# A change to a kernel

A Trainium2 kernel in Tile. Each change is traced through the code before it is run; then its result is given, and at the end why.

## The inputs

From the reference program:

~~~python
D_MODEL = 1024
BATCH = 1
SEQ = 128
DEPTH = 2
DEC_BATCH = 1
DEC_SEQ = 256
PAST_LEN = 128
GRID_W = 64
N_BRANCH = 4
BRANCH_W = 256
RET_HEADS = 4
RET_DK = 64
RET_DV = 64
S5_GROUPS = 16
S5_GROUP_CH = 16
S5_STATE = 64
GLA_HEADS = 4
GLA_DK = 32
GLA_DV = 64
GLA_RANK = 16
GLA_TAU = 16.0
NA_HEADS = 4
NA_DH = 64
NA_WIN_H = 8
NA_WIN_W = 16
D_FF = 4 * D_MODEL
CHUNK = 64
QBLOCK = 128
ROPE_BASE = 10000.0
EPS = 1e-6
IN_SIZES = (RET_HEADS * RET_DK, RET_HEADS * RET_DK, RET_HEADS * RET_DV, RET_HEADS * RET_DV,
            S5_GROUPS * S5_GROUP_CH,
            GLA_HEADS * GLA_DK, GLA_HEADS * GLA_DK, GLA_HEADS * GLA_DV, GLA_HEADS * GLA_DV, 2 * GLA_RANK,
            NA_HEADS * NA_DH, NA_HEADS * NA_DH, NA_HEADS * NA_DH)
D_IN = sum(IN_SIZES)
kernel_name = 'hybrid_diffusion_gated_branch_step'
_first_inputs = setup_inputs
_narrow_inputs = setup_inputs
~~~

The reference program's inputs, by name, type and shape:

~~~text
x_prompt: float32 [1, 128, 1024]
x_sample: float32 [1, 256, 1024]
c: float32 [1, 1024]
cache_na_k: float32 [1, 2, 128, 4, 64]
cache_na_v: float32 [1, 2, 128, 4, 64]
state_ret: float32 [1, 2, 2, 4, 64, 64]
state_s5: float32 [1, 2, 2, 16, 64, 2]
state_gla: float32 [1, 2, 2, 4, 32, 64]
c_ctx: float32 [1024]
w_ada: float32 [2, 1024, 6144]
b_ada: float32 [2, 6144]
g_norm: float32 [2, 4, 1024]
w_in: float32 [2, 1024, 2848]
ret_log_decay: float32 [2, 2, 4]
ret_gn: float32 [2, 256]
s5_lambda_re: float32 [2, 2, 16, 64]
s5_lambda_im: float32 [2, 2, 16, 64]
s5_log_dt: float32 [2, 2, 16]
s5_b_re: float32 [2, 2, 16, 64, 16]
s5_b_im: float32 [2, 2, 16, 64, 16]
s5_c_re: float32 [2, 2, 16, 16, 64]
s5_c_im: float32 [2, 2, 16, 16, 64]
s5_d: float32 [2, 256]
s5_w_glu: float32 [2, 256, 512]
s5_b_glu: float32 [2, 512]
gla_w_gate: float32 [2, 2, 16, 128]
gla_b_gate: float32 [2, 2, 128]
gla_gn: float32 [2, 256]
na_rpb: float32 [2, 4, 15, 31]
w_branch: float32 [2, 4, 256, 1024]
w_merge: float32 [2, 1024, 4096]
b_merge: float32 [2, 4096]
w_out: float32 [2, 1024, 1024]
w_mlp1: float32 [2, 1024, 4096]
w_mlp2: float32 [2, 4096, 1024]
~~~

## The kernel

This version passes the check below. Parts that the changes do not touch are left out, as marked.

~~~python
import math
from contextlib import ExitStack, contextmanager, nullcontext
from itertools import chain
import numpy as np
import concourse.bacc as bacc
import concourse.bass as bass
from concourse import bass_utils, mybir
from concourse.tile import TileContext
F32 = mybir.dt.float32
F32R = mybir.dt.float32r
I32 = mybir.dt.int32
U8 = mybir.dt.uint8
AF = mybir.ActivationFunctionType
ALU = mybir.AluOpType
ADD, SUB, MUL = ALU.add, ALU.subtract, ALU.mult
D = 1024
NCTX = 128
NLAT = 256
T = NCTX + NLAT
DEPTH = 2
KT = D // 128
EPS = 1e-6
G = 16
NB = T // 8
GRID_W = 64
_OFF = np.cumsum([0, 256, 256, 256, 256, 256, 128, 128, 256, 256, 32, 256, 256, 256])
O_RQ, O_RK, O_RV, O_RG, O_SU, O_GQ, O_GK, O_GV, O_GG, O_GLR, O_NQ, O_NK, O_NV = [int(o) for o in _OFF[:13]]
PR_BG, PR_SET, PR_NORM = 150, 60, 400
GAIN2 = 20
TAIL = 5
NH = 32
NW = 3
NPRE = 3
NRAW = 3
# ... lines 35 to 37 left out
NA_RATE = 2
FOUR = ([((0, 1, 2), (k,)) for k in range(3)] + [((3,), range(3))] + [(range(4), (k,)) for k in range(3, 6)]
        + [((b,), (6, 7)) for b in range(4)])
C_GN, C_BADA, C_BMRG, C_BGLU, C_RGN, C_GGN, C_GB, C_RLC, C_RLB = 0, 32, 80, 112, 116, 118, 120, 122, 126
NCOL = 134
class Kernel:
    def __init__(self, ctx, tc, d):
        self.tc, self.nc, self.d = tc, tc.nc, d
        ent = ctx.enter_context
        self.sb = ent(tc.tile_pool(name="sb", bufs=1))
        self.ps = ent(tc.tile_pool(name="ps", bufs=1, space=bass.MemoryType.PSUM))
# ... lines 49 to 52 left out
        self.after = {}
        self.behind = None
        self.tables = []
        self.extra = []
        self.nraw = NRAW
        self.jobs = []
        self.out = [None] * 4
    def tile(self, tag, shape, dt=F32, bufs=1):
        self.n += 1
        return self.sb.tile(list(shape), dt, tag=tag, name=f"{tag}_{self.n}", bufs=bufs)
    def c1(self, shape=(128, T), dt=F32):
        return self.tile("c1", shape, dt, 4)
    def c3(self, shape, dt=F32):
        return self.tile("c3", shape, dt, 3)
    def g1(self, shape=(128, T), dt=F32):
        return self.tile("g1", shape, dt, 2)
    def g3(self, shape, dt=F32):
        return self.tile("g3", shape, dt, 3)
    def r3(self, shape, dt=F32):
        return self.tile("r3", shape, dt, 2)
    def mid(self, shape, dt=F32):
        return self.tile("mid", shape, dt, 3)
    def sm(self, shape, dt=F32):
        return self.tile("sm", shape, dt, 7)
    def few(self, n, dt=F32):
        return self.tile("few", [128, n], dt, 9)
    def row(self, tag, dt=F32, shape=(128, 8, T)):
        return self.tile(tag, shape, dt, 1)
    def psum(self, tag, shape, bufs):
        self.n += 1
        return self.ps.tile(list(shape), F32, tag=tag, name=f"{tag}_{self.n}", bufs=bufs)
    def mmps(self, n=T, p=128):
        return self.psum("mm", [p, n], 3)
    def xps(self, n=512, p=128):
        return self.psum("mx", [p, n], 3)
    def yps(self, n=512, p=128):
        return self.psum("my", [p, n], 2)
    def split(self, hi, lo, src):
        self.nc.scalar.copy(hi, src)
        self.nc.vector.tensor_tensor(lo, src, hi.bitcast(F32), op=SUB)
    def prefetch(self, n):
        nc = self.nc
        while len(self.loaded) < n and (self.stream or self.raws):
            self.load_raw()
            self.high()
            self.low()
    def high(self):
        self.load_raw()
        raw = self.raws.pop(0)
        cols = raw.shape[-1]
        if self.extra:
            wh, wl = self.extra.pop(0)
        else:
            wh = self.tile("wh", [128, 1024], F32R, NW)
            wl = self.tile("wl", [128, 1024], F32R, NW)
# ... lines 108 to 111 left out
    def spare_w(self):
        return [self.r3([128, 1024], F32R) for _ in range(2)]
    def low(self):
        wh, wl, raw = self.half
        cols = raw.shape[-1]
        self.nc.vector.tensor_tensor(wl[:, :cols], raw, wh[:, :cols].bitcast(F32), op=SUB)
        self.loaded.append((wh, wl))
        self.load_raw()
    def load_raw(self):
        while self.stream and len(self.raws) < self.nraw:
            ap = self.stream.pop(0)
            raw = self.tile("wf", [128, 1024], bufs=NRAW)[:, :ap.shape[-1]]
            self.nc.sync.dma_start(raw, ap)
            self.raws.append(raw)
    def next_w(self, jobs=True):
        self.prefetch(NPRE)
        if jobs:
            self.step()
        return self.loaded.pop(0)
    def start(self, job, rate=1, later=0):
        self.jobs.append([job, rate, later])
        return job
    def thin(self, job, of, pieces):
        for n in range(1 << 30):
            if n * pieces // of != (n + 1) * pieces // of and next(job, self) is self:
                return
            yield
    def piece(self, j):
        with self.background(j[2]) if j[2] else nullcontext():
            more = next(j[0], self) is not self
        if not more:
            self.jobs.remove(j)
        return more
    def step(self):
        for j in list(self.jobs):
            for _ in range(j[1]):
                if not self.piece(j):
                    break
    def finish(self, *jobs):
        while any(not jobs or j[0] in jobs for j in self.jobs):
            for j in list(self.jobs):
                if not jobs or j[0] in jobs:
                    self.piece(j)
    def mm3(self, out, lh, ll, rh, rl, start, stop):
        mm = self.nc.tensor.matmul
        mm(out, lh, rh, start=start, stop=False)
        mm(out, lh, rl, start=False, stop=False)
        mm(out, ll, rh, start=False, stop=stop)
    def gemm_a(self, out, xs, start=True, stop=True, m=128):
        wh, wl = self.next_w()
        for k, (xh, xl) in enumerate(xs):
            self.mm3(out, wh[:, k * m:(k + 1) * m], wl[:, k * m:(k + 1) * m], xh, xl,
                     start and k == 0, stop and k == len(xs) - 1)
    def gemm_first(self, xs, ordered=True):
        ps = [self.mmps(), self.mmps(), self.mmps(), self.xps()[:, 0:T]]
        mm = self.nc.tensor.matmul
        x, xs, w = [], iter(xs), None
        for bs, ks in FOUR:
            n, last = len(self.traced()), self.traced()[-1]
            while len(x) <= max(ks):
                x.append(next(xs))
            if not w:
                self.prefetch(len(self.loaded) + len(self.extra))
                w = [self.loaded.pop(0) for _ in ps]
                for _ in w:
                    self.step()
            for low in range(2):
                for k in ks:
                    for p, (wh, wl) in [(ps[b], w[b]) for b in bs]:
                        ws = slice(k * 128, (k + 1) * 128)
                        if low:
                            mm(p, wh[:, ws], x[k][1], start=False, stop=k == KT - 1)
                        else:
                            mm(p, wh[:, ws], x[k][0], start=k == 0, stop=False)
                            mm(p, wl[:, ws], x[k][0], start=False, stop=False)
            if ordered and len(bs) == 1 and max(ks) == KT - 1 and bs[0]:
                for i in self.traced()[n:]:
                    self.no_sync(i, last.name)
        return ps
    def acc(self):
        b = [[self.yps(), self.yps()], [self.mmps(512), self.xps()], [self.mmps(512), self.mmps(512)]]
        return b[::-1]
    def rows(self, acc, i, half, x, w, start, stop):
        cs, ws = slice(i * 128, (i + 1) * 128), slice(half * 512, (half + 1) * 512)
        self.mm3(acc[i][half], x[0][:, cs], x[1][:, cs], w[0][:, ws], w[1][:, ws], start, stop)
    def gemm_rows(self, acc, x, start):
        w = self.next_w()
        for i in (2, 1, 0) if start else range(3):
            for half in range(2):
                self.rows(acc, i, half, x, w, start, False)
    def boundary(self, acc, xs, room, residual, norm):
        self.extra += [(room[i], room[i + 1]) for i in range(0, len(room), 2)]
        self.prefetch(TAIL)
        w = [self.loaded.pop(0) for _ in range(TAIL)]
        junk = self.mid([128, 512])
        if norm:
            self.extra += [self.spare_w(), [self.mid([128, 1024], F32R) for _ in range(2)]]
        def tail(i, half, ns=range(TAIL)):
            for n in ns:
                self.rows(acc, i, half, xs[n], w[n], False, n == TAIL - 1)
        def split(bs, cs, ks):
            for low in range(2):
                for b in bs:
                    wh, wl = self.loaded[b]
                    for k in ks:
                        ws = slice(k * 128, (k + 1) * 128)
                        o, xh, xl = ps[b][:, cs], self.hh[:, k, cs], self.hl[:, k, cs]
                        if low:
                            self.nc.tensor.matmul(o, wh[:, ws], xl, start=False, stop=k == KT - 1)
                        else:
                            self.nc.tensor.matmul(o, wh[:, ws], xh, start=k == 0, stop=False)
                            self.nc.tensor.matmul(o, wl[:, ws], xh, start=False, stop=False)
        def do(steps, n=1):
            for _ in range(n):
                next(steps)
        with self.in_order(), self.first():
            R = [residual(i, junk) for i in range(3)]
# ... lines 229 to 235 left out
            N = [self.normed(i, norm) for i in range(3)]
            tail(0, 0), tail(0, 1)
            do(R[0])
            self.prefetch(1)
            do(R[0], 3)
            tail(1, 0), tail(1, 1)
# ... lines 242 to 252 left out
            do(N[1])
            tail(2, 1, range(3, TAIL))
            do(N[1])
            do(N[0])
            do(N[1], 4)
            do(R[2])
            ps = [self.mmps(), self.mmps(), self.mmps(), self.xps()[:, 0:T]]
            a, b, lo, hi = slice(0, 256), slice(256, T), range(4), range(4, KT)
            split((0, 1), a, lo)
            split((0, 1), a, hi)
            self.prefetch(3)
            do(R[2])
            split((2,), a, range(KT))
            do(R[2], 2)
            self.prefetch(4)
            do(N[2])
            split((3,), a, range(KT))
            do(N[2], 4)
            for ks in (lo, hi):
# ... lines 272 to 276 left out
    def load(self, tag, name, shape, dt=F32, eng=None):
        t = self.tile(tag, shape, dt)
        (eng or self.nc.gpsimd).dma_start(t, self.d[name])
        return t
    def constants(self):
        nc = self.nc
        self.ident = self.load("ident", "c_ident", [128, 128], eng=nc.sync)
        self.negh = self.tile("negh", [128, 12])
        nc.vector.memset(self.negh, -0.5)
    def constants_late(self):
        nc = self.nc
        self.cent = self.load("cent", "c_cent", [128, 128], eng=nc.sync)
        self.perm = self.load("perm", "c_perm", [128, 128], eng=nc.sync)
        self.bones = self.load("bones", "c_bones", [128, 2], eng=nc.sync)
        gm = self.mid([128, 5, 32])
        nc.sync.dma_start(gm, self.d["c_gmask"])
        self.gmask = self.tile("gmask", [128, 5, 32], U8)
        nc.scalar.copy(self.gmask, gm)
# ... lines 295 to 311 left out
    def cmul(self, eng, ore, oim, are, aim, bre, bim, shape, tmp, conj=False):
        p, q = tmp(shape), tmp(shape)
        eng.tensor_tensor(ore, are, bre, op=MUL)
        eng.tensor_tensor(p, aim, bim, op=MUL)
        eng.tensor_tensor(oim, are, bim, op=MUL)
        eng.tensor_tensor(q, aim, bre, op=MUL)
        eng.tensor_tensor(ore, ore, p, op=ADD if conj else SUB)
        eng.tensor_tensor(oim, oim, q, op=SUB if conj else ADD)
    def s5_setup(self):
# ... lines 321 to 373 left out
        coef = self.tile("s5coef", [128, 2, n])
# ... lines 375 to 382 left out
        mu = self.tile("s5mu", [128, 2, 2, n])
# ... lines 384 to 387 left out
        pw = self.tile("s5pw", [128, 2, n, 9])
        pv = self.tile("s5pv", [128, 2, n, 8])
# ... lines 390 to 399 left out
    def s5_part(self, l, c):
        a, dr = divmod(c, 2)
        o = dr * 8 + 2 * a
        return slice(o, o + 2), slice(l * 16 + o, l * 16 + o + 2)
# ... lines 404 to 443 left out
    def s5_readout(self, l, bc, bbd):
        nc, d = self.nc, self.d
        dg = self.tile("dg", [128, 2, 16])
# ... lines 447 to 449 left out
        for c in range(9):
            if c < 8:
# ... lines 452 to 455 left out
                self.cmul(nc.gpsimd, w[:, 0], w[:, 1],
                          bc[:, 1, 0, dp].unsqueeze(2).to_broadcast(sh), bc[:, 1, 1, dp].unsqueeze(2).to_broadcast(sh),
                          self.s5_pw[:, 0, ldp].unsqueeze(3).to_broadcast(sh),
                          self.s5_pw[:, 1, ldp].unsqueeze(3).to_broadcast(sh), sh, self.g1, conj=True)
                nc.sync.dma_start(d["s5_w"][l, a, :, :, dr], w[:, :, :, 1 - dr:9 - dr].rearrange("p r j a h -> p r j (a h)"))
            if prev is not None:
# ... lines 462 to 482 left out
    def silu_c(self):
        nc = self.nc
        self.cb = [self.tile("fa", [128, D]), self.tile("fb", [128, 1536])[:, 0:D]]
        for g in range(2):
            cb, th = self.cb[g], self.mid([128, D])
            nc.sync.dma_start(cb, self.d["c2"][g:g + 1, :].to_broadcast([128, D]))
            nc.scalar.activation(th, cb, AF.Tanh, scale=0.5)
            nc.vector.scalar_tensor_tensor(cb, th, 1.0, cb, op0=ADD, op1=MUL)
    def layer_cols(self, l):
        cols = self.tile("cols", [128, NCOL], bufs=2)
        self.nc.sync.dma_start(cols, self.d["cols"][l])
        mod = self.tile("mod", [128, 48, 2], bufs=2)
        return cols, mod
# ... lines 496 to 508 left out
    def ada_load(self, t):
        ws = []
        for n in (2 * t, 2 * t + 1):
            if n < 12 and n % 3 == 0:
                self.w_rows = self.row("r" + "ABCD"[n // 3], shape=(128, 3, 4, 2, 128))
            w = self.w_rows[:, n % 3] if n < 12 else (self.r3 if n < 14 else self.mid)([128, 4, 2, 128])
            self.nc.sync.dma_start(w, self.d["w_ada0"][t, n % 2])
            ws.append(w)
        return ws
    def ada_first(self, xt):
        nc = self.nc
        self.cols, self.mod = cols, mod = self.cm[0]
        fb = self.tile("fb", [128, 1536])
# ... lines 522 to 530 left out
        for _ in range(3):
            self.high()
            self.low()
        for t in range(1, KT):
            if t == 2:
                self.s5prm = self.load("s5prm", "s5_prm", [128, 5, 16 * DEPTH], eng=nc.sync)
                with self.background(PR_SET):
                    self.s5_setup()
            if t == RAW4:
                raw = self.mid([128, 1024])
                nc.sync.dma_start(raw, self.stream.pop(0))
                self.raws.append(raw)
            ws.append(self.ada_load(t))
        self.nraw = NRAW
        self.load_raw()
        self.constants_late()
        for tag in ("rA", "rD"):
            w = self.row(tag, F32R, (128, 2, 1024))
            self.extra.append((w[:, 0], w[:, 1]))
        self.hh, self.hl = self.row("hh", F32R), self.row("hl", F32R)
        scale = self.tile("ma0", [128, 8, 2], bufs=2)
        j = self.ident.rearrange("p (s h r) -> p s h r", s=2, h=2)
# ... lines 553 to 555 left out
        for t in range(KT):
            with self.first():
# ... lines 558 to 562 left out
                res = self.tile("fa", [128, D])[:, t * 128:(t + 1) * 128]
                nc.vector.tensor_copy(res, ps[:, 0:128])
                pt = self.xps()
                nc.tensor.matmul(pt[:, 0:4], res, sel, start=True, stop=True)
                for g in range(2):
                    nc.vector.scalar_tensor_tensor(m[:, :, t, g], pt[:, 0:4].rearrange("p (s r) -> p s r", s=2)[:, :, g],
# ... lines 569 to 578 left out
    def mod_scale(self, tag, part, gn, plus1, half):
        v = self.nc.vector
        o = self.tile(tag, [128, 8, 2], bufs=2)
        gb = self.cols[:, C_GN + 8 * gn:C_GN + 8 * gn + 8].unsqueeze(2).to_broadcast([128, 8, 2])
        with self.first():
            v.scalar_tensor_tensor(o, self.mod[:, 8 * part:8 * part + 8], 1.0 if plus1 else 0.0, gb, op0=ADD, op1=MUL)
            if half:
                v.tensor_scalar(o, o, 0.5, None, op0=MUL)
        return o
    def rstd(self, a, b=None):
        v, r = self.few(1), self.few(1)
        if b is None:
            self.nc.vector.tensor_scalar(v, a, EPS, None, op0=ADD)
        else:
            self.nc.vector.scalar_tensor_tensor(v, a, EPS, b, op0=ADD, op1=ADD)
        self.nc.gpsimd.tensor_tensor(r, v, self.negh[:, 0:1], op=ALU.pow)
        return r
    def gain_rows(self, l, which, part, gn, half, tag):
        nc, d = self.nc, self.d["gain"]
        o = self.sm([128, 2, 8])
        gb = self.cols[:, C_GN + 8 * gn:C_GN + 8 * gn + 8].unsqueeze(2).to_broadcast([128, 8, 2])
        nc.vector.scalar_tensor_tensor(o.rearrange("p g k -> p k g"), self.mod[:, 8 * part:8 * part + 8],
                                       0.5 if half else 1.0, gb, op0=MUL, op1=MUL)
        ps = self.xps()
        nc.tensor.matmul(ps[0:16, 0:128], o.rearrange("p g k -> p (g k)"), self.ident, start=True, stop=True)
        rows = self.g1([16, 128])
        nc.scalar.copy(rows, ps[0:16, 0:128])
        nc.gpsimd.dma_start(d[l, which].rearrange("g (k f) -> (g k) f", f=128), rows)
        t = self.row(tag, shape=(128, 3, D))
        for g in range(2):
            nc.gpsimd.dma_start(t[:, g], d[l, which, g:g + 1].to_broadcast([128, D]))
        return t[:, 0:2], t[:, 2].bitcast(F32R)
    def first(self):
        return self.tc.high_priority(PR_NORM)
    def no_sync(self, i, before):
        info = mybir.DependencyInfo(mybir.DependencyClass.NoSync, mybir.DependencyReason.DATA)
        self.tc.add_manual_dep(i, before, info, reason="order")
    def traced(self):
        return self.nc.cur_bb.bb.instructions
    @contextmanager
    def in_order(self):
        traced = self.traced()
        n = len(traced)
        yield
        nc = self.nc
        last = {e.engine: None for e in (nc.tensor, nc.vector, nc.scalar, nc.gpsimd)}
        for j, i in enumerate(traced[n:], n):
            if i.engine in last:
                if last[i.engine]:
                    self.no_sync(i, last[i.engine])
                last[i.engine] = i.name
        self.after = last
    @contextmanager
    def background(self, later):
        traced = self.traced()
        n = len(traced)
        self.tc.cur_priority += later
        yield
        self.tc.cur_priority -= later
        for i in traced[n:]:
            if self.after.get(i.engine):
                self.no_sync(i, self.after[i.engine])
    def hold(self):
        e = (self.nc.vector.engine, self.nc.scalar.engine, self.nc.gpsimd.engine)
        self.after = {i.engine: i.name for i in self.traced() if i.engine in e}
    def norm_first(self):
        nc = self.nc
        xt = self.row("rE")
        for i in range(3):
            x, s = self.x[:, i], self.few(1)
# ... lines 649 to 656 left out
    def transposed(self, x, q):
        ps = self.xps().rearrange("p (k n) -> p k n", k=4)
        for j in range(4):
            k = 4 * q + j
            self.nc.tensor.transpose(ps[:, j], x[:, k * 128:(k + 1) * 128], self.ident)
        return ps
    def residual(self, i, acc, scale, gain, more, junk):
        nc = self.nc
        V, A = nc.vector, nc.scalar
        g = min(i, 1)
        s = self.few(4)
        x, m = self.x[:, i], self.m[:, i]
        halves = slice(0, 512), slice(512, D)
        for h, hs in enumerate(halves):
            A.activation(junk, acc[h], AF.Square, scale=scale * D ** -0.5, accum_out=s[:, h:h + 1])
            if h:
                r = self.rstd(s[:, 0:1], s[:, 1:2])
            V.tensor_tensor(m[:, hs], acc[h], gain[:, g, hs], op=MUL)
        yield
        for h, hs in enumerate(halves):
            V.scalar_tensor_tensor(x[:, hs], m[:, hs], r, x[:, hs], op0=MUL, op1=ADD)
            if more:
                A.activation(junk, x[:, hs], AF.Square, scale=D ** -0.5, accum_out=s[:, 2 + h:3 + h])
            else:
                nc.sync.dma_start(self.d["o_x"][i][:, hs], x[:, hs])
        if not more:
            return
        yield
        r = self.rstd(s[:, 2:3], s[:, 3:4])
        yield
        A.activation(m[:, halves[0]], x[:, halves[0]], AF.Copy, scale=r)
        V.tensor_scalar(m[:, halves[1]], x[:, halves[1]], r, None, op0=MUL)
        yield
    def normed(self, i, norm):
        nc = self.nc
        V, A = nc.vector, nc.scalar
# ... lines 693 to 712 left out
    def h_pairs(self):
        self.hh, self.hl = self.row("hh", F32R), self.row("hl", F32R)
        return [(self.hh[:, k], self.hl[:, k]) for k in range(KT)]
    def gate_silu(self, o, hs):
        nc = self.nc
        for i in range(2):
            ps = self.mmps()
            self.gemm_a(ps, hs)
            th = self.c1()
            nc.scalar.activation(th, ps, AF.Tanh, scale=0.5)
            nc.vector.scalar_tensor_tensor(o[:, i], th, 1.0, ps, op0=ADD, op1=MUL)
# ... lines 724 to 737 left out
    def put_branches(self):
        self.brh, self.brl = self.row("rE", F32R), self.row("rX", F32R)
        for br in (1, 3, 0, 2):
            for i in range(2):
                self.split(self.brh[:, 2 * br + i], self.brl[:, 2 * br + i], self.out[br][:, i])
    def head_norm(self, o, gate, gn):
        nc = self.nc
        vps = self.xps()
        for i in range(2):
            ps = self.xps()
            nc.tensor.matmul(ps[:, 0:T], self.cent, o[:, i], start=True, stop=True)
            sq = self.c1()
            nc.scalar.activation(sq, ps[:, 0:T], AF.Square)
            nc.vector.tensor_copy(o[:, i], ps[:, 0:T])
            for j in range(3):
                nc.tensor.matmul(vps[:, i * 6 + 2 * j:i * 6 + 2 * j + 2], sq[:, j * 128:(j + 1) * 128], self.bones,
                                 start=True, stop=True)
        r = self.few(12)
        nc.vector.tensor_scalar(r, vps[:, 0:12], EPS, None, op0=ADD)
        nc.gpsimd.tensor_tensor(r, r, self.negh, op=ALU.pow)
        for i in range(2):
            ps = self.xps()
            for j in range(3):
                for par in range(2):
                    c = i * 6 + 2 * j + par
                    nc.tensor.matmul(ps[64 * par:64 * par + 64, j * 128:(j + 1) * 128], r[:, c:c + 1].to_broadcast([128, 64]),
                                     self.ident, start=True, stop=True)
            nc.vector.tensor_tensor(o[:, i], o[:, i], ps[:, 0:T], op=MUL)
            nc.vector.scalar_tensor_tensor(o[:, i], o[:, i], gn[:, i:i + 1], gate[:, i], op0=MUL, op1=MUL)
    def s5_in(self, l, first):
# ... lines 768 to 776 left out
        self.u8 = self.tile("u8", [128, G, NB])
# ... lines 778 to 781 left out
    def s5_read(self, l):
        nc, d, g = self.nc, self.d, self.nc.gpsimd
        vx = self.row("rC", shape=(128, 2, 2, 16, NB))
        vs, xs = vx[:, 0], vx[:, 1]
        for a in range(4):
# ... lines 787 to 790 left out
            for j in range(2):
                for dr in range(2):
                    for ri in range(2):
                        for par in range(2):
                            r = slice(64 * par, 64 * par + 64)
                            nc.tensor.matmul(pv[r, j, dr, ri], vt[:, ri, dr, j, r], self.u8[:, 4 * a + 2 * j + par],
                                             start=True, stop=True)
            for ri in range(2):
                f0, b0 = slice(2 * a, 2 * a + 2), slice(8 + 2 * a, 10 + 2 * a)
# ... lines 800 to 831 left out
    def s5_spread(self):
        nc, xs = self.nc, self.s5_vx[:, 1]
        xbd = self.row("rB", shape=(128, 2, 2, 16, NB))
        for par in range(2):
            nc.vector.memset(xbd[64 * par:64 * par + 64, 1 - par], 0.0)
        for par in range(2):
            r = slice(64 * par, 64 * par + 64)
            for ri in range(2):
                nc.scalar.copy(xbd[r, par, ri, 0:8], xs[r, ri, 0:8])
                nc.scalar.copy(xbd[r, par, ri, 8:16, 0:16], xs[r, ri, 8:16, 15::-1])
                nc.scalar.copy(xbd[r, par, ri, 8:16, 16:48], xs[r, ri, 8:16, 47:15:-1])
        self.xbd = xbd
# ... lines 844 to 895 left out
    def gla_in(self, l, hs):
# ... lines 897 to 901 left out
        self.gcum = cum.rearrange("p (a i n) -> p a i n", a=2, i=3)
        gx = self.row("rX", shape=(128, 3072))
        self.qbd = gx[:, 0:1536].rearrange("p (h n) -> p h n", h=4)
        self.gg = gx[:, 1536:2304].rearrange("p (a n) -> p a n", a=2)
        wgate = gx[0:32, 2304:2560].rearrange("p (a n) -> p a n", a=2)
        self.gnear = gx[:, 2560:2944].rearrange("p (a n) -> p a n", n=32)
        self.ra = self.row("rA", shape=(128, 3072))
        glr = self.ra[0:32, 2560:2944]
        self.delta = ft[:, 2310:2694]
# ... lines 911 to 920 left out
        self.gemm_a(ps, hs, m=32)
# ... lines 922 to 924 left out
        for dr in range(2):
            ps = self.xps()
            nc.tensor.matmul(ps[:, 0:T], wgate[:, dr], glr, start=True, stop=True)
            b = self.cols[:, C_GB + dr:C_GB + dr + 1]
            nc.scalar.activation(az[:, dr], ps[:, 0:T], AF.Abs, bias=b)
# ... lines 930 to 940 left out
    def gla_mix(self, l):
        nc = self.nc
        V, P, A = nc.vector, nc.gpsimd, nc.scalar
# ... lines 944 to 950 left out
        def grams(ps, kx, i, w, flip):
            for b in range(128 // w):
                o = i * 128 + w * (b ^ flip)
                nc.tensor.matmul(ps[w * b:w * b + w], kx[:, i * 128 + w * b:i * 128 + w * b + w], qbd[:, :, o:o + w],
                                 start=True, stop=True, tile_position=(0, w * b))
        def decays(lv):
            s = 1 << lv
# ... lines 958 to 1021 left out
        tot = self.tile("tot", [128, 2])
# ... lines 1023 to 1026 left out
        for kt, qt, dr in ((1, 2, 0), (2, 1, 1)):
# ... lines 1028 to 1030 left out
            ps = self.xps()
            nc.tensor.matmul(ps, kf[:, dr, kt * 128:(kt + 1) * 128], qbd[:, :, cs], start=True, stop=True)
            A.copy(far[:, kt - 1], ps.rearrange("p (h n) -> p h n", n=128))
        yield
        for dr in range(2):
# ... lines 1036 to 1039 left out
            ps = self.xps()
            nc.tensor.matmul(ps[:, 0:256], kt, v[:, 0], start=True, stop=True)
            so = self.g1([128, 256])
            A.copy(so, ps[:, 0:256])
# ... lines 1044 to 1066 left out
    def ret_in(self, hs):
        nc = self.nc
        ft = self.row("rD", shape=(128, 3072))
        f = [ft[:, i * 768:(i + 1) * 768] for i in range(4)]
        rope = self.r3([128, 2, NLAT])
# ... lines 1072 to 1075 left out
        for dst, sc in ((self.rq, 1.0), (self.rk, 0.125)):
            for pr in range(2):
# ... lines 1078 to 1081 left out
                pp = self.xps()
                nc.tensor.matmul(pp[:, 0:NLAT], self.perm, raw[:, NCTX:T], start=True, stop=True)
                m, c = self.c1([128, NLAT]), self.c1([128, NLAT])
                nc.vector.tensor_tensor(m, pp[:, 0:NLAT], rope[:, 1], op=MUL)
# ... lines 1086 to 1089 left out
    def ret_mix(self, l):
        nc = self.nc
        V, A = nc.vector, nc.scalar
        v, q, k = self.rv, self.rq, self.rk
        rs = self.tile("rs", [128, 768])
# ... lines 1095 to 1098 left out
        nc.gpsimd.dma_start(u, self.d["c_up"])
        for pr in range(2):
            lg = [self.cols[:, C_RLC + 2 * dr + pr:C_RLC + 2 * dr + pr + 1] for dr in range(2)]
            tb = self.r3([128, 768])
            qt = tb[:, 0:512].rearrange("p (d n) -> p d n", d=2)
            kt = tb[:, 512:768].rearrange("p (d n) -> p d n", d=2)
            A.activation(qt[:, 0], u[:, 1:257], AF.Exp, scale=lg[0])
            A.activation(qt[:, 1], u[:, 256:0:-1], AF.Exp, scale=lg[1])
            A.activation(kt[:, 0], u[:, 127::-1], AF.Exp, scale=lg[0])
            A.activation(kt[:, 1], u[:, 0:128], AF.Exp, scale=lg[1])
            V.tensor_tensor(qt, qt, q[:, pr, NCTX:T].unsqueeze(1).to_broadcast([128, 2, NLAT]), op=MUL)
            V.tensor_tensor(kt, kt, k[:, pr, 0:NCTX].unsqueeze(1).to_broadcast([128, 2, NCTX]), op=MUL)
            for dr in range(2):
                ps = self.xps(128)
                nc.tensor.transpose(ps, kt[:, dr], self.ident)
                kx = self.c1([128, 128])
                A.copy(kx, ps)
                ps = self.xps(128)
                nc.tensor.matmul(ps, kx, v[:, 0, pr * 128:(pr + 1) * 128], start=True, stop=True)
                for par in range(2):
                    r = slice(64 * par, 64 * par + 64)
                    A.copy(sout[r, pr, dr], ps[r, 64 * par:64 * par + 64])
            yield
            po = self.yps()
            for dr in range(2):
                nc.tensor.matmul(po[:, 128:384], s0[:, pr, dr], qt[:, dr], start=dr == 0, stop=False)
            for par in range(2):
                h = 2 * pr + par
                r = slice(64 * par, 64 * par + 64)
                b = [self.cols[:, C_RLB + 4 * dr + h:C_RLB + 4 * dr + h + 1] for dr in range(2)]
                rd, rn = self.c1(), self.c1()
                V.tensor_scalar(rd, self.delta, 0.0, b[0], op0=ALU.max, op1=MUL)
                V.tensor_scalar(rn, self.delta, 0.0, b[1], op0=ALU.min, op1=MUL)
                V.tensor_tensor(rd, rd, rn, op=SUB)
                A.activation(rd, rd, AF.Exp)
                V.tensor_tensor(rd[:, 128:256], rd[:, 128:256], self.ident, op=ADD)
                pc = self.xps(128)
                nc.tensor.matmul(pc, k[r, pr, 0:NCTX], q[r, pr, 0:NCTX], start=True, stop=True)
                ps = self.xps()
                for n, i in enumerate((2, 1)):
                    nc.tensor.matmul(ps[:, n * 256:(n + 1) * 256], k[r, pr, i * 128:(i + 1) * 128], q[r, pr, NCTX:T],
                                     start=True, stop=True)
                sl = self.r3([128, 640])
                V.tensor_tensor(sl[:, 512:640], pc, rd[:, 128:256], op=MUL)
                for n in range(2):
                    V.tensor_tensor(sl[:, n * 256:(n + 1) * 256], ps[:, n * 256:(n + 1) * 256],
                                    rd[:, n * 128:n * 128 + 256], op=MUL)
                hv = v[:, :, h * 64:(h + 1) * 64]
                nc.tensor.matmul(po[r, 0:128], hv[:, 0], sl[:, 512:640], start=False, stop=False)
                nc.tensor.matmul(po[r, 128:384], hv[:, 2], sl[:, 0:256], start=False, stop=False)
                nc.tensor.matmul(po[r, 128:384], hv[:, 1], sl[:, 256:512], start=False, stop=True)
            A.copy(q[:, pr], po[:, 0:T])
            yield
        nc.gpsimd.dma_start(self.d["o_ret"][l], sout)
        self.head_norm(q, self.rg, self.rgn_h)
        yield
        self.out[0] = q
    def na_in(self, l, hs, first):
        nc = self.nc
        self.ft = self.row("rE", shape=(128, 3072))
        self.nk = self.tile("fa", [128, 2, 512])
        fb = self.tile("fb", [128, 1536])
        self.nq = fb[:, 0:768].rearrange("p (a n) -> p a n", a=2)
        self.nv = fb[:, 768:1536].rearrange("p (a n) -> p a n", a=3)
        nc.gpsimd.dma_start(self.nk[:, :, T:512], self.d["na_k"][l])
        for i in range(2):
            ps = first[i] if i < len(first) else self.mmps()
            if i >= len(first):
                self.gemm_a(ps, hs)
            with self.first():
                nc.scalar.mul(self.nq[:, i], ps, 0.125)
            if i < len(first) and l == 0:
                self.behind = self.traced()[-1].name
        for pr in range(2):
            ps = self.mmps()
            self.gemm_a(ps, hs)
            with self.first():
                nc.scalar.copy(self.nk[:, pr, 0:T], ps)
        self.gemm_v(self.nv, hs)
        nc.gpsimd.dma_start(self.d["o_nk"][l], self.nk[:, :, 0:NCTX])
        nc.gpsimd.dma_start(self.d["o_nv"][l], self.nv[:, 0])
    def na_mix(self, l):
        nc = self.nc
        V, A = nc.vector, nc.scalar
        q, k, v = self.nq, self.nk, self.nv
        cv = self.ft[:, 2694:2950]
        nc.gpsimd.dma_start(cv, self.d["na_v"][l])
        rb = self.row("rB", shape=(128, 3072))
        unit = 0
        for pr in range(2):
            for i in range(3):
                for par in range(2):
                    h = 2 * pr + par
                    r = slice(64 * par, 64 * par + 64)
                    n = 384 if i else 128
                    o = 1024 * (unit % 3)
                    unit += 1
                    s, pT, bias = rb[:, o:o + n], rb[:, o + 384:o + 384 + n], rb[:, o + 768:o + 1024]
                    ps = self.yps()
                    nc.tensor.matmul(ps[:, 0:n], q[r, pr, 128 * i:128 * (i + 1)], k[r, pr, 128:512] if i else k[r, pr, 0:128],
                                     start=True, stop=True)
                    if i:
                        nc.sync.dma_start(bias, self.d["na_bias"][l, pr, :, par, i - 1])
                        V.tensor_tensor(s[:, 0:256], ps[:, 0:256], bias, op=ADD)
                        A.copy(s[:, 256:384], ps[:, 256:384])
                    else:
                        A.copy(s, ps[:, 0:n])
                    mx, sm, rs = self.few(1), self.few(1), self.few(1)
                    V.tensor_reduce(mx, s, axis=mybir.AxisListType.X, op=ALU.max, negate=True)
                    A.activation(s, s, AF.Exp, bias=mx, accum_out=sm)
                    V.reciprocal(rs, sm)
                    V.tensor_scalar(s, s, rs, None, op0=MUL)
                    yield
                    pt = self.yps()
                    for j in range(n // 128):
                        nc.tensor.transpose(pt[:, j * 128:(j + 1) * 128], s[:, j * 128:(j + 1) * 128], self.ident)
                    A.copy(pT, pt[:, 0:n])
                    vs = [v[:, 1], v[:, 2], cv] if i else [v[:, 0]]
                    for j, lv in enumerate(vs):
                        nc.tensor.matmul(pt[r, 384:512], lv[:, h * 64:(h + 1) * 64], pT[:, j * 128:(j + 1) * 128],
                                         start=j == 0, stop=j == len(vs) - 1)
                    A.copy(q[r, pr, 128 * i:128 * (i + 1)], pt[r, 384:512])
                    yield
        self.out[3] = q
    def gates(self, gt, t, hs):
        nc = self.nc
        for n in range(4):
            ps = self.mmps()
            self.gemm_a(ps, hs)
            c = n * 8 + t
            nc.scalar.activation(self.gate(gt, t)[:, n], ps, AF.Tanh, scale=0.5, bias=self.bmrg_h[:, c:c + 1])
    def gate(self, gt, t):
        return gt[t // 2 % 2][:, t % 2 * 4:t % 2 * 4 + 4]
    def up(self, dt, gt, mgh, mgl):
        nc = self.nc
        wh, wl = self.next_w(jobs=False)
        us = []
        banks = (self.xps, self.xps, self.mmps, self.mmps) if dt % 2 else (self.yps, self.yps, self.mmps, self.xps)
        for n in range(4):
            ps = banks[n]()[:, 0:T]
            for k in range(2):
                ws = slice((2 * n + k) * 128, (2 * n + k + 1) * 128)
                self.mm3(ps, wh[:, ws], wl[:, ws], self.brh[:, 2 * n + k], self.brl[:, 2 * n + k], k == 0, k == 1)
            u = self.c1()
            with self.first():
                nc.vector.scalar_tensor_tensor(u, self.gate(gt, dt)[:, n], 1.0, ps, op0=ADD, op1=MUL)
            us.append(u)
        nc.gpsimd.tensor_tensor(us[0], us[0], us[1], op=ADD)
        nc.gpsimd.tensor_tensor(us[2], us[2], us[3], op=ADD)
        nc.vector.tensor_tensor(us[0], us[0], us[2], op=ADD)
        self.split(mgh[:, dt], mgl[:, dt], us[0])
    def mixers(self, l, hs, hook, first):
        first = self.s5_in(l, first)
        hook("s5")
        if l:
            s5 = self.start(chain(range(2), self.s5_read(l), self.s5_scan(l)))
        self.na_in(l, hs, first)
        na = self.start(self.na_mix(l), NA_RATE)
        self.gla_in(l, hs)
        self.gemm_v(self.gv, hs)
        self.gate_silu(self.gg, hs)
        hook("scan")
        if l == 0:
            s5 = self.start(chain(self.s5_read(l), self.s5_scan(l)), 2)
        gla = self.start(self.gla_mix(l))
        self.ret_in(hs)
        self.finish(s5, na)
        self.s5_spread()
        ret = self.start(self.ret_mix(l))
        s5 = self.start(self.s5_out(l))
        gt = [self.row("rC")]
        self.gates(gt, 0, hs)
        hook("gates")
        self.gates(gt, 1, hs)
        self.finish(s5)
        gt.append(self.row("rB"))
        self.gates(gt, 2, hs)
        self.gates(gt, 3, hs)
        self.finish(gla, ret)
        self.put_branches()
        return gt
    def merge(self, hs, gt):
        mgh, mgl = self.row("rA", F32R), self.row("rD", F32R)
        for t in range(KT):
            self.up(t, gt, mgh, mgl)
            if t + 4 < KT:
                self.gates(gt, t + 4, hs)
        return [(mgh[:, k], mgl[:, k]) for k in range(KT)]
    def out_proj(self, l, mg):
        nc, d = self.nc, self.d
        self.x = self.row("rX", shape=(128, 3, D))
        for i in range(3):
            nc.sync.dma_start(self.x[:, i], d["x"][i] if l == 0 else d["x_mid"][i])
        gain, r0 = self.gain_rows(l, 0, 2, 1, True, "rB")
        self.m = self.row("rE", shape=(128, 3, D))
        r = self.row("rC", F32R, (128, 3, D))
        acc = self.acc()
        for k in range(KT - TAIL):
            self.gemm_rows(acc, mg[k], k == 0)
        self.finish()
        norm = self.norm(l, 3)
        hs = self.h_pairs()
        return hs, self.boundary(acc, mg[KT - TAIL:], (r[:, 0], r[:, 1], r[:, 2], r0),
                                 lambda i, junk: self.residual(i, acc[i], 0.5, gain, True, junk), norm)
    def mlp(self, l, hs, first, norm):
        nc = self.nc
        self.m = self.row("rE", shape=(128, 3, D))
        ring = [self.row(t, F32R) for t in ("rA", "rB")]
        hid = [(ring[0][:, i % 8], ring[1][:, i % 8]) for i in range(NH)]
        def act(i, ps):
            rl, sq = self.c1(), self.c1()
            nc.scalar.activation(rl, ps, AF.Relu)
            nc.scalar.activation(sq, rl, AF.Square)
            self.split(*hid[i], sq)
        def up(i):
            ps = self.xps()[:, 0:T]
            self.gemm_a(ps, hs)
            act(i, ps)
        for i in range(4):
            act(i, first[i])
        up(4)
        acc = self.acc()
        for i in range(NH - TAIL):
            self.gemm_rows(acc, hid[i], i == 0)
            up(i + TAIL)
            if i == GAIN2:
                gain, r0 = self.gain_rows(l, 1, 5, 3, False, "rC")
        r = self.row("rD", F32R, (128, 3, D))
        self.finish()
        norm = norm() if norm else None
        hs = self.h_pairs() if norm else None
        return hs, self.boundary(acc, hid[NH - TAIL:], (r[:, 0], r[:, 1], r[:, 2], r0),
                                 lambda i, junk: self.residual(i, acc[i], 1.0, gain, norm, junk), norm)
    def norm(self, l, part):
        self.cols, self.mod = self.cm[l]
        return (self.mod_scale(f"ma{part}", part + 1, 2 * part // 3, True, False), self.mod[:, 8 * part:8 * part + 8])
    def layer(self, l, hs, hook, first):
        nc, d = self.nc, self.d
        self.cols, self.mod = self.cm[l]
        self.bmrg_h = self._half("bmh", C_BMRG, 32)
        self.bglu_h = self._half("bgh", C_BGLU, 4)
        self.rgn_h = self._half("rgh", C_RGN, 2)
        self.ggn_h = self._half("ggh", C_GGN, 2)
        if l:
            for i in range(3):
                nc.gpsimd.dma_start(d["x_mid"][i], self.x[:, i])
        gt = self.mixers(l, hs, hook, first)
        mg = self.merge(hs, gt)
        hs, first = self.out_proj(l, mg)
        hook("norm3")
        return self.mlp(l, hs, first, (lambda: self.norm(l + 1, 0)) if l < DEPTH - 1 else None)
    def _half(self, tag, c, n):
        o = self.tile(tag, [128, n], bufs=2)
        self.nc.vector.tensor_scalar(o, self.cols[:, c:c + n], 0.5, None, op0=MUL)
        return o
    def weights(self, l):
        d = self.d
        out = list(d["w_in"][l, i] for i in range(22))
        out = out[0:2] + out[8:14] + out[2:4] + [d["w_glr"][l]] + out[4:8] + out[14:]
        mrg = [d["w_merge"][l, i] for i in range(32)]
        br = [d["w_branch"][l, i] for i in range(8)]
        out += mrg[0:16]
        for t in range(4):
            out += [br[t]] + mrg[16 + 4 * t:20 + 4 * t]
        out += br[4:8]
        out += [d["w_out"][l, i] for i in range(8)]
        up, down = ([d[w][l, i] for i in range(NH)] for w in ("w_mlp1", "w_mlp2"))
        out += up[:TAIL]
        for i in range(NH - TAIL):
            out += [down[i], up[i + TAIL]]
        out += down[NH - TAIL:]
        return out
    def run(self):
        nc, d = self.nc, self.d
        self.x = self.row("rX", shape=(128, 3, D))
        for i in range(3):
            nc.sync.dma_start(self.x[:, i], d["x"][i])
        self.c2t = self.load("c2t", "c2t", [128, 8, 2], eng=nc.sync)
        self.constants()
        self.cm = cm = [self.layer_cols(l) for l in range(DEPTH)]
        with self.first():
            xt = self.norm_first()
        first = self.gemm_first(self.ada_first(xt), False)
        hs = [(self.hh[:, k], self.hl[:, k]) for k in range(KT)]
        for l in range(DEPTH):
            def hook(where):
                if where == "s5" and l == 0:
                    self.hold()
                    with self.background(PR_BG):
                        for j in self.s5_tables(0):
                            self.tables.append(self.start(chain(range(LAG0), j), 1, PR_BG))
                if where == "scan":
                    self.finish(*self.tables)
                if where == "gates":
                    self.silu_c()
                    job = chain(self.ada(l, cm[l], 16, 8), self.ada(l, cm[l], 24, 16))
                    self.start(self.thin(job, *ADA_MIX), 1, PR_BG)
                if where == "norm3" and l == 0:
                    job = chain(self.ada(0, cm[0], 40, 8), self.ada(1, cm[1], 0, 16))
                    self.start(self.thin(job, *ADA_MLP), 1, PR_BG)
                    with self.background(PR_BG):
                        for j in self.s5_tables(1):
                            self.tables.append(self.start(self.thin(j, *S5_MLP), 1, PR_BG))
                if where == "norm3" and l:
                    self.start(self.thin(self.ada(l, cm[l], 40, 8), *ADA_MLP), 1, PR_BG)
            hs, first = self.layer(l, hs, hook, first)
def body(tc, d):
    with ExitStack() as ctx:
        dram = ctx.enter_context(tc.tile_pool(name="dram", bufs=1, space=bass.MemoryType.DRAM))
        for k, s in SCRATCH.items():
            d[k] = dram.tile(list(s), F32, tag=k, name=k)
        Kernel(ctx, tc, d).run()
def _blocks(w):
    k, n = w.shape
    return np.ascontiguousarray(w.reshape(k // 128, 128, n // 128, 128).transpose(2, 1, 0, 3)).reshape(n // 128, 128, k)
def _consts():
    f = np.float32
    c = {}
    eye = np.eye(128, dtype=f)
    c["c_ident"] = eye
    blk = np.kron(np.eye(2), np.full((64, 64), 1.0 / 64)).astype(f)
    c["c_cent"] = (eye - blk).astype(f)
    c["c_bones"] = np.ascontiguousarray(blk[:, ::64])
    perm = np.zeros((128, 128), f)
    fr = np.arange(128)
    part = np.where(fr % 32 < 16, fr + 16, fr - 16)
    perm[part, fr] = 1.0
    c["c_perm"] = perm
    t = np.arange(NLAT)
    inv = (10000.0 ** (-np.arange(16, dtype=f) / 16)).astype(f)
    pos = np.where((fr % 64 < 32)[:, None], (t // GRID_W)[None], (t % GRID_W)[None]).astype(f)
    ang = pos * inv[fr % 16][:, None]
    sgn = np.where(fr % 32 < 16, -1.0, 1.0).astype(f)
    c["c_rope"] = np.ascontiguousarray(np.stack([np.cos(ang), np.sin(ang) * sgn[:, None]], 1).astype(f))
    x = np.arange(384)[None] - 128 - np.arange(128)[:, None]
    c["c_delta"] = x.astype(f)
    u = np.arange(257, dtype=f)
    c["c_up"] = np.ascontiguousarray(np.broadcast_to(u, (128, 257)))
    m = np.zeros((128, 5, 32), f)
    j, i = np.arange(128)[:, None] % 32, np.arange(32)[None]
    for lv in range(5):
        s = 1 << lv
        m[:, lv] = (j // (2 * s) == i // (2 * s)) & ((j // s) % 2 != (i // s) % 2)
    c["c_gmask"] = m
    return c
def _bias_index():
    t = np.arange(NLAT)
    r, c = t // GRID_W, t % GRID_W
    cs = np.clip(c - 8, 0, GRID_W - 16)
    ok = (c[None] >= cs[:, None]) & (c[None] < cs[:, None] + 16)
    ri = r[None] - r[:, None] + 7
    ci = np.clip(c[None] - c[:, None] + 15, 0, 30)
    return np.where(ok, ri * 31 + ci, 15 * 31)
def layout(i):
    f = np.float32
    i = {k: np.asarray(v) for k, v in i.items()}
    a = dict(_consts())
    x = np.concatenate([i["x_prompt"][0], i["x_sample"][0]], 0)
    a["x"] = x.reshape(3, 128, D)
    a["c2"] = np.stack([i["c_ctx"], i["c"][0]])
    a["c2t"] = np.ascontiguousarray(a["c2"].reshape(2, 8, 128).transpose(2, 1, 0))
    L = DEPTH
    def colz(v):
        return v.reshape(-1, 128).T
    cols = np.zeros((L, 128, NCOL), f)
    for l in range(L):
        cols[l, :, C_GN:C_GN + 32] = colz(i["g_norm"][l])
        cols[l, :, C_BADA:C_BADA + 48] = colz(i["b_ada"][l])
        cols[l, :, C_BMRG:C_BMRG + 32] = colz(i["b_merge"][l])
        cols[l, :, C_BGLU:C_BGLU + 4] = colz(i["s5_b_glu"][l])
        cols[l, :, C_RGN:C_RGN + 2] = colz(i["ret_gn"][l])
        cols[l, :, C_GGN:C_GGN + 2] = colz(i["gla_gn"][l])
        cols[l, :, C_GB:C_GB + 2] = colz(i["gla_b_gate"][l])
        lg = i["ret_log_decay"][l]
        cols[l, :, C_RLC:C_RLC + 4] = np.repeat(lg, 64, axis=1).reshape(4, 128).T
        cols[l, :, C_RLB:C_RLB + 8] = np.broadcast_to(lg.reshape(8), (128, 8))
    a["cols"] = cols
    a["w_ada0"] = i["w_ada"][0][:, 0:2048].reshape(2, 4, 128, 2, 8, 128).transpose(4, 0, 2, 1, 3, 5)
    a["w_ada"] = np.ascontiguousarray(i["w_ada"].transpose(0, 2, 1)).reshape(L, 48, 128, D)
    def tok(w):
        return w.reshape(2, 4, 128, 256).transpose(0, 2, 1, 3).reshape(2, 128, 1024)
    def wi(l, o, n):
        return i["w_in"][l][:, o:o + n]
    win = []
    for l in range(L):
        fm = lambda o, n: list(_blocks(np.ascontiguousarray(wi(l, o, n))))
        tm = lambda o: list(tok(np.ascontiguousarray(wi(l, o, 256))))
        win.append(np.stack(fm(O_SU, 256) + fm(O_GQ, 128) + fm(O_GK, 128) + tm(O_GV) + fm(O_GG, 256)
                            + fm(O_NQ, 256) + fm(O_NK, 256) + tm(O_NV)
                            + fm(O_RQ, 256) + fm(O_RK, 256) + tm(O_RV) + fm(O_RG, 256)))
    a["w_in"] = np.stack(win)
    a["w_glr"] = np.stack([np.ascontiguousarray(
        wi(l, O_GLR, 32).reshape(8, 128, 32).transpose(1, 0, 2)).reshape(128, 256) for l in range(L)])
# ... lines 1492 to 1502 left out
    def st(v):
        return v.reshape(L, 2, 8, 2, 64).transpose(3, 4, 0, 1, 2).reshape(128, L * 16)
# ... lines 1505 to 1535 left out
OUTS = {
# ... lines 1537 to 1539 left out
SCRATCH = {
    "x_mid": (3, 128, D), "gain": (DEPTH, 2, 2, D), "s5_u": (DEPTH, 256, T), "s5_y": (DEPTH, 256, T), "s5_strip": (DEPTH, 256, 240),
    "s5_vt": (DEPTH, 4, 128, 2, 2, 2, 128), "s5_w": (DEPTH, 4, 128, 2, 2, 2, 128),
}
def unlayout(r):
    y = r["o_x"].reshape(T, D)
    nk = r["o_nk"].transpose(0, 3, 2, 1).reshape(DEPTH, NCTX, 4, 64)
    nv = r["o_nv"].reshape(DEPTH, NCTX, 4, 64)
    ret = r["o_ret"].reshape(DEPTH, 2, 64, 2, 2, 64).transpose(0, 4, 3, 1, 2, 5).reshape(DEPTH, 2, 4, 64, 64)
    s5 = r["o_s5"].reshape(DEPTH, 2, 64, 2, 2, 8).transpose(0, 4, 5, 1, 2, 3).reshape(DEPTH, 2, 16, 64, 2)
    gl = r["o_gla"].reshape(DEPTH, 2, 4, 32, 4, 64)
    gl = np.stack([gl[:, :, h, :, h] for h in range(4)], 2)
    c = np.ascontiguousarray
    return (c(y[None, :NCTX]), c(y[None, NCTX:]), c(nk[None]), c(nv[None]), c(ret[None]), c(s5[None]), c(gl[None]))
def kernel(**inputs):
# ... lines 1555 to 1557 left out
    for k, v in a.items():
        d[k] = nc.dram_tensor(k, list(v.shape), mybir.dt.from_np(v.dtype), kind="ExternalInput").ap()
    for k, s in OUTS.items():
        d[k] = nc.dram_tensor(k, list(s), F32, kind="ExternalOutput").ap()
    with TileContext(nc, schedule_with_timeline_sim=True) as tc:
        body(tc, d)
    if not nc.is_finalized():
# ... lines 1565 to 1568 left out
~~~

## The check

Each version is built for the chip and then run in the instruction-level simulator with its race detector on. The run must end, and the outputs must be finite and agree with the reference within bounds. A version can fail by a data race, a semaphore race, a deadlock, NaN or inf, wrong values, a read of memory that it has not written, or a refusal by the build. The simulator fills memory that was never written with NaN and refuses most reads of bytes that still belong to an earlier tile. Tile gives a tile its slot at its first write; tiles of one tag take their slots in the order in which the code first writes them, while other ready work may be reordered; a deadlock over slots is found when the kernel is built. The race detector takes semaphore waits and drains, with what follows from them, as order. Queue order serves between TensorE's matmuls and transposes, except in the row-tile case below; on another engine it does not order a compute instruction's write after an earlier compute instruction's read, whatever the distance. It also counts as data races, when nothing orders them, two engines on one PSUM bank and 32-partition quadrant, reads included; two matmuls from different row tiles of one tiling mode into one bank and quadrant; and two Pool instructions in which different Q7 cores both read or both write the same 16 partitions, the cores being counted from each operand's start partition. A wait on an engine's compute instruction covers its earlier compute instructions. Most reads of SBUF or PSUM bytes last written under another tensor's name are refused, padding included.

## Change 1, to the kernel above

~~~diff
--- before.py
+++ after.py
@@ -1286,19 +1286,24 @@
         return [(mgh[:, k], mgl[:, k]) for k in range(KT)]
     def out_proj(self, l, mg):
         nc, d = self.nc, self.d
+        r = self.row("rC", F32R, (128, 3, D))
+        self.extra.append((r[:, 0], r[:, 1]))
+        self.prefetch(NPRE + 1)
+        acc = self.acc()
+        for k in range(KT - TAIL):
+            self.gemm_rows(acc, mg[k], k == 0)
+            if k == 0:
+                gain, r0 = self.gain_rows(l, 0, 2, 1, True, "rB")
+                self.extra.append((r[:, 2], r0))
+                self.prefetch(NPRE + 2)
         self.x = self.row("rX", shape=(128, 3, D))
         for i in range(3):
             nc.sync.dma_start(self.x[:, i], d["x"][i] if l == 0 else d["x_mid"][i])
-        gain, r0 = self.gain_rows(l, 0, 2, 1, True, "rB")
         self.m = self.row("rE", shape=(128, 3, D))
-        r = self.row("rC", F32R, (128, 3, D))
-        acc = self.acc()
-        for k in range(KT - TAIL):
-            self.gemm_rows(acc, mg[k], k == 0)
         self.finish()
         norm = self.norm(l, 3)
         hs = self.h_pairs()
-        return hs, self.boundary(acc, mg[KT - TAIL:], (r[:, 0], r[:, 1], r[:, 2], r0),
+        return hs, self.boundary(acc, mg[KT - TAIL:], (),
                                  lambda i, junk: self.residual(i, acc[i], 0.5, gain, True, junk), norm)
     def mlp(self, l, hs, first, norm):
         nc = self.nc
~~~

### Trace

1. Hunk, in order.
   - `r = self.row("rC", F32R, (128, 3, D))` moves to the top of `out_proj`, and `(r[:, 0], r[:, 1])` joins `self.extra`, followed by `prefetch(4)`.
   - `acc` (2 `my`, 3 `mm`, 1 `mx` bank) and the three `gemm_rows` trips move up.
   - Inside trip k=0, `gain_rows(..., "rB")` runs, `(r[:, 2], r0)` joins `extra`, and `prefetch(5)` follows.
   - The `rX` load of x and the `rE` tile m move behind the loop.
   - `boundary` receives `()` as room.

2. Row tags. Does `r` overwrite live gates? `rC` holds gt[0], which `gate(gt, t)` selects for t=0,1,4,5. Its last reader is `up(5)`, so the first write of r waits for that. `rB` holds gt[1], last read in `up(7)`, and the gain DMA into `t[:, g]` waits for it. `rX` and `rE` hold brl and brh, also last read in `up(7)`. These transitions all lead backward to finished work.

3. PSUM. With `acc` open, `mx` has 3 slots and acc takes one; the `xps` in `gain_rows` takes another. `mlp` also calls `gain_rows` with `acc` open, and it goes back after `nc.scalar.copy(rows, ...)`. Banks are distinct, so no accumulation group loses its bits. The matmul has a [128,16] stationary operand and a [128,128] moving operand, giving 16x128, which is legal.

4. The new operands. `r[:, 0]`, `r[:, 1]`, `r[:, 2]` and `r0` are each [128,1024] F32R, the shape of a wh/wl tile. `low` writes `wl[:, :cols]` and the body of `high` is partly left out, but its pair feeds the same use. `r0` is the third row of the gain tile, which the two gain DMAs into `t[:, g]`, g=0,1, do not touch.

5. Weight count on entry. The last `next_w` in `merge` is in `up(7)`: `prefetch(3)`, then pop. Two entries remain, w0 and w1 of the eight w_out blocks. `extra` is empty by then, since the pairs added by the earlier boundary or by `ada_first` are consumed by the first prefetches. Both w0 and w1 sit in `wh`/`wl` slots; the third slot held the block `up(7)` reads.

6. `prefetch(4)`: w2 pops the extra and lands in (r0row, r1row) of rC. w3 finds `extra` empty and takes the third `wh` slot after `up(7)`. Loaded: w0 wh, w1 wh, w2 rC, w3 wh.

7. Trip k=0: `next_w` loads nothing and pops w0; three remain. After `gain_rows`, `prefetch(5)`: w4 takes (r[:, 2], r0); w5 takes w0's `wh` slot, which trip 0 releases. Loaded: w1, w2, w3, w4, w5.

8. Trip k=1 pops w1, leaving four, so nothing loads. Trip k=2 pops w2, leaving w3, w4, w5; `prefetch(3)` asked for no more. `KT - TAIL` is 3, so the loop ends. The rC pair of w2 is now spent, and nothing puts it back in `extra`.

9. Boundary. `self.extra +=` an empty list, then `self.prefetch(TAIL)` needs five: w3, w4, w5 plus w6 and w7. Both take `wh` tiles. w6 gets w1's slot. Does w7 find one? `NW = 3`, and the live `wh` tiles are w3, w5 and w6. w7 is a fourth, so its first write must wait until w3 is released.
   For comparison, the earlier code entered with two blocks in `wh`, put two in the room pairs and one in the third `wh` slot: three `wh` tiles, which fits.

10. Could w3 be released before w7 is needed? `w = [loaded.pop(0) ...]` makes w[0]=w3 and w[4]=w7. `tail(0, 0)` runs `for n in ns` over range(5), so its last products read w7. Next `tail(0, 1)` starts with n=0, reading w3, and `tail(1, 0)`, `tail(1, 1)` read it too. These stand in `with self.in_order()`, which chains the TensorE instructions with `no_sync(i, last[i.engine])`. So the w7 matmul of `tail(0, 0)` must go before w3's further readers.
    The split into w7 waits for w3's release, that release waits for `tail(0, 1)` and later, and those stand behind a matmul waiting for w7. That is a cycle. Lines 229 to 235 and 242 to 252 are left out, but the printed full `tail(0, 0)` followed by `tail(0, 1)` suffices.

11. Remaining places: moving the x loads behind the loop leaves them before `residual`, their first reader, and the tile dependency orders them. `self.m` is written in `residual` before reading. Neither adds a fault.

12. Forecast: the slot cycle between w7 and w3 on tag `wh`/`wl` is certain on every schedule and is met while the kernel is built, in layer 0, before any data could be wrong. No other fault competes. A deadlock is expected.

Verdict before the run: it deadlocks (chance of passing: 4 in 100).

### Result

The version deadlocked.

~~~text
DeadlockException: Deadlock detected!
Tile fa_1436_7791 (needed by I-7793, InstDMACopy from kernel.py::1163) is waiting for a slot of tag 'fa' of pool 'sb' (bufs=1); all of that tag's slots are held by fa_585_3097.
Tile rX_1466_8015 (needed by I-8018, InstMemset from kernel.py::912) is waiting for a slot of tag 'rX' of pool 'sb' (bufs=1); all of that tag's slots are held by rX_893_4675.
Tile wh_901_4691 (needed by I-4693, InstTensorCopy from kernel.py::109) is waiting for a slot of tag 'wh' of pool 'sb' (bufs=3); all of that tag's slots are held by wh_870_4577, wh_887_4627, wh_898_4685.
Tile wf_903_4695 (needed by I-4696, InstDMACopy from kernel.py::124) is waiting for a slot of tag 'wf' of pool 'sb' (bufs=3); all of that tag's slots are held by wf_886_4625, wf_889_4631, wf_900_4689.
If the tiles on a line above must be live at the same time, raise bufs= for their tag or give some of them another tag.
  line 1567, in kernel: with TileContext(nc, schedule_with_timeline_sim=True) as tc:
~~~

## Trying a fix

Steps 8 to 10 found this: `wh_901` is w7's high tile; `wh_870`, `wh_887` and `wh_898` are w3, w5 and w6. The pair handed over early and spent on w2, with the `()` passed to `boundary`, set it off. A repair can return w2's spent pair, `r[:, 0]` and `r[:, 1]`, sparing one `wh`/`wl` pair.

~~~diff
--- before.py
+++ after.py
@@ -1304,5 +1304,5 @@
         norm = self.norm(l, 3)
         hs = self.h_pairs()
-        return hs, self.boundary(acc, mg[KT - TAIL:], (),
+        return hs, self.boundary(acc, mg[KT - TAIL:], (r[:, 0], r[:, 1]),
                                  lambda i, junk: self.residual(i, acc[i], 0.5, gain, True, junk), norm)
     def mlp(self, l, hs, first, norm):
~~~

w6 now takes the rC pair after trip k=2 has read w2 there, and w7 takes w1's `wh` slot. Live then are w3, w5 and w7 in `wh`, w4 and w6 outside: three, as NW allows. `extra` is empty again before `spare_w`. The reuse adds only a wait on trip k=2, which precedes the boundary. A second fault from the moved gain or x loads, hidden so far, is the remaining risk. Chance of passing: 87 in 100.

The patched version passed the check.

The run confirms that w2's pair, returned to `extra`, lets the five tail blocks fit; the patched version was not run on a chip. It cures the fault: w6 takes rC and w7 a freed `wh` slot. The early prefetches stay. The split of w6 into the rC pair must await the reads of w2 in trip k=2; its load into `wf` need not. Appending the pair after the loop should serve too, but was not run.

## Why change 1 failed

Tiles of one tag take their slots in the code order of their first writes, and a slot frees only after its tile's last read or write. The limit is the kernel's `NW = 3`; the order that closes the cycle comes from `in_order`. Before the change both room pairs were handed over at `boundary`, so each held a tail block and neither was spent on a block that the loop consumes.

On a chip. The build stops while the instructions are being ordered, so no program exists and nothing reaches a chip.

The trace in hindsight. The forecast was right, and by the right cause. Steps 5 to 9 decided it by counting the slots, and step 10 closed the cycle; these hold. Step 5's claim that `extra` is empty on entry leaned partly on left-out lines; the message bears it out. That r's rows, `r0` and the moved x load are harmless was not run in the failing version, since the build stopped. The patched version keeps them, and passes.

To carry over. When spare buffers are handed to a weight prefetch earlier, count which block lands in which pair at each trip: a spare spent on a block that the loop consumes is not there for the tail blocks that must all be live together, unless it is handed back.
